# A change to a kernel

A Trainium2 kernel in raw Bass. Each change is traced through the code before it is run; then its result is given, and at the end why.

## The inputs

From the reference program:

~~~python
D_MODEL = 1024
BATCH = 1
SEQ = 256
DEPTH = 2
CHUNK = 64
N_A_LAYERS = max(1, DEPTH // 2)
N_B_LAYERS = DEPTH - N_A_LAYERS
N_HEADS = 16
HEAD_DIM = D_MODEL // N_HEADS
Q_BLOCK = 128
CONV_K = 31
N_EXPERTS = 16
N_GROUPS = 4
EXPERTS_PER_GROUP = N_EXPERTS // N_GROUPS
TOP_K = 2
D_EXPERT = D_MODEL
MOE_BLOCK = 256
ALPHA = (2.0 * DEPTH) ** 0.25
BETA = (8.0 * DEPTH) ** -0.25
LN_EPS = 1e-5
kernel_name = "yoco_conformer_fox_grouped_moe_deepnorm"
_drawn_inputs = setup_inputs
def setup_inputs(seed: int = 0) -> dict:
    key = jax.random.key(seed)
    ks = jax.random.split(key, 32)
    D, H, F, E = D_MODEL, N_HEADS, D_EXPERT, N_EXPERTS
    f32 = jnp.float32
    def nrm(i, shape, scale):
        return jax.random.normal(ks[i], shape, f32) * scale
    w_kvf = jnp.concatenate([
        nrm(20, (D, D), D ** -0.5),
        nrm(21, (D, D), BETA * D ** -0.5),
        nrm(22, (D, H), 0.1 * D ** -0.5)], axis=1)
    return {
        "x": nrm(0, (BATCH, SEQ, D), 1.0),
        "c": nrm(1, (BATCH, D), 1.0),
        "w_ada": nrm(2, (DEPTH, D, 6 * D), 0.1 * D ** -0.5),
        "b_ada": nrm(3, (DEPTH, 6 * D), 0.01),
        "ln_mix_g": 1.0 + nrm(4, (DEPTH, D), 0.02),
        "ln_mix_b": nrm(5, (DEPTH, D), 0.02),
        "ln_ffn_g": 1.0 + nrm(6, (DEPTH, D), 0.02),
        "ln_ffn_b": nrm(7, (DEPTH, D), 0.02),
        "w_pw1": nrm(8, (N_A_LAYERS, D, 2 * D), D ** -0.5),
        "b_pw1": nrm(9, (N_A_LAYERS, 2 * D), 0.01),
        "w_dw": nrm(10, (N_A_LAYERS, CONV_K, 1, D), CONV_K ** -0.5),
        "b_dw": nrm(11, (N_A_LAYERS, D), 0.01),
        "conv_ln_g": 1.0 + nrm(12, (N_A_LAYERS, D), 0.02),
        "conv_ln_b": nrm(13, (N_A_LAYERS, D), 0.02),
        "w_pw2": nrm(14, (N_A_LAYERS, D, D), BETA * D ** -0.5),
        "b_pw2": nrm(15, (N_A_LAYERS, D), 0.01),
        "w_ada_kv": nrm(16, (D, 2 * D), 0.1 * D ** -0.5),
        "b_ada_kv": nrm(17, (2 * D,), 0.01),
        "w_kvf": w_kvf,
        "b_f": 1.0 + 4.0 * jax.random.uniform(ks[23], (H,), f32),
        "w_q": nrm(24, (N_B_LAYERS, D, D), D ** -0.5),
        "w_o": nrm(25, (N_B_LAYERS, D, D), BETA * D ** -0.5),
        "router_w": nrm(26, (D, E), D ** -0.5),
        "router_b": nrm(27, (E,), 0.01),
        "w_gate": nrm(28, (DEPTH, E, D, F), D ** -0.5),
        "w_up": nrm(29, (DEPTH, E, D, F), D ** -0.5),
        "w_down": nrm(30, (DEPTH, E, F, D), BETA * F ** -0.5),
    }
def setup_inputs(seed=0):
    import zlib
    import numpy as np
    out = dict(_drawn_inputs(seed))
    spreads = {}
    factors = {'b_pw1': 3.617, 'conv_ln_g': 3.615, 'b_ada_kv': 4.046}
    for name, (base, spread) in spreads.items():
        noise = np.random.default_rng([zlib.crc32(name.encode()), seed]).standard_normal(out[name].shape)
        drawn = base * np.exp(spread * noise) if base else spread * noise
        out[name] = __import__('jax').numpy.asarray(drawn.astype(out[name].dtype))
    for name, factor in factors.items():
        out[name] = (out[name] * factor).astype(out[name].dtype)
    return out
~~~

## The kernel

This version passes the check below. Parts that the changes do not touch are left out, as marked.

~~~python
import collections
import math
from contextlib import ExitStack
import concourse.bass as bass
from concourse import mybir
F32 = mybir.dt.float32
I32 = mybir.dt.int32
ALU = mybir.AluOpType
ACT = mybir.ActivationFunctionType
AX = mybir.AxisListType
P = 128
BANK = 512
SLOTS = 32
STRIPS = 4
RING = 8
MASKED = -1e30
LN_EPS = 1e-5
def trunk_kernel(nc, x, c, w_ada, b_ada, ln_mix_g, ln_mix_b, ln_ffn_g, ln_ffn_b,
                 w_pw1, b_pw1, w_dw, b_dw, conv_ln_g, conv_ln_b, w_pw2, b_pw2,
                 w_ada_kv, b_ada_kv, w_kvf, b_f, w_q, w_o,
                 router_w, router_b, w_gate, w_up, w_down, out):
    DEPTH, E, D, F = w_gate.shape
    SEQ = x.shape[1]
    TAPS = w_dw.shape[1]
    HEADS = b_f.shape[0]
    HD = D // HEADS
    GROUPS, PER = 4, 4
    TT = SEQ // P
    KD = D // P
    KH = KD // 2
    HALF = D // 2
    PAD = TAPS - 1
    ALPHA = (2.0 * DEPTH) ** 0.25
    assert (D, F, TT, HD, E, DEPTH) == (1024, 1024, 2, 64, GROUPS * PER, 2)
    QUART = D // STRIPS
    NC = QUART // P
    assert HALF == BANK and SLOTS * STRIPS == P
    ROW_BA, ROW_BB, ROW_BDW, ROW_LNG, ROW_LNB = range(TAPS, TAPS + 5)
    NROWS = TAPS + 5
    FOURS = (TAPS + 3) // 4
    SHIFTED = SEQ + 4 * (FOURS - 1)
    ADA_G = 4
# ... lines 43 to 47 left out
    L_ADAKV = L_PW2 + 2
# ... lines 49 to 51 left out
    L_WK = L_ADA1_G1 + ADA_G
    L_WV = L_WK + 2
    L_WQ = L_WV + 2
    L_WO = L_WQ + 2
    L_ADA1_G2 = L_WO + 2
    L_MOE1 = L_ADA1_G2 + ADA_G
    LOADS = L_MOE1 + 6 * E
    EXTRA = 1
    home, earlier, visit, opens = [], [], [], {}
# ... lines 61 to 72 left out
        earlier.append(None if i in opens else last_in.get(s))
# ... lines 74 to 76 left out
    def frees(index):
        experts = sum(min(max(index + 1 - first, 0), 6 * E) for first in (L_MOE0, L_MOE1))
        of_expert = any(first <= index < first + 6 * E for first in (L_MOE0, L_MOE1))
        return of_expert, experts if of_expert else index + 1 - experts
    def halves(w):
        return w.rearrange("(h k p) f -> h p k f", h=2, p=P)
    def long_halves(w):
        return w.rearrange("(h p k) f -> h p k f", h=2, p=P)
# ... lines 85 to 98 left out
    with ctx:
        def sb(name, shape, dt=F32):
            return ctx.enter_context(nc.sbuf_tensor(name, shape, dt))
        def sem(name):
            return ctx.enter_context(nc.semaphore(name))
        def slot(index):
            return ring[:, home[index], :] if home[index] < RING else spare
# ... lines 106 to 121 left out
        before = sb("before", [P, P])
# ... lines 123 to 154 left out
        def part(n, **kw):
            a = work[:, at[0]:at[0] + n]
            at[0] += n
            return a.rearrange(kw["to"], **{k: v for k, v in kw.items() if k != "to"}) if kw else a
        Xg = part(QUART)
        XT = part(QUART, to="p (c s) -> p c s", c=NC)
        hh = part(QUART)
        MOST = SEQ // SLOTS
# ... lines 163 to 165 left out
        G = part(TT * SLOTS, to="p (t s) -> p t s", t=TT)
        GW = [part(TT * P, to="p (t r s) -> p t r s", t=TT, r=STRIPS) for _ in range(2)]
        GWT = part(SEQ)
# ... lines 169 to 175 left out
        U = part(KD * (SEQ + PAD + 1), to="p (k t) -> p k t", k=KD)
        CV = part(KD * SEQ, to="p (k t) -> p k t", k=KD)
        colrows = part(D)
        brow = part(D)
        SG = part(2 * SEQ, to="p (b t) -> p b t", b=2)
# ... lines 181 to 183 left out
        KT = part(KD * SEQ, to="p (k t) -> p k t", k=KD)
        QT = part(KD * SEQ, to="p (k t) -> p k t", k=KD)
        V = part(TT * D, to="p (t d) -> p t d", t=TT)
# ... lines 187 to 191 left out
        PAIRS = HEADS // 2
        Q_AHEAD = 2
        PR = hflat[:, 0:4 * 3 * P].rearrange("p (b r n) -> p b r n", b=2, r=2)
# ... lines 195 to 197 left out
        PRT = [hflat[:, 4 * 3 * P:5 * 3 * P], part(3 * P)]
        assert at[0] <= 7168 - SEQ
        def diagonal(i, s):
            return (QT, KT)[s // 2][:, i, (s % 2) * P:(s % 2 + 1) * P]
        PS = ctx.enter_context(nc.psum_tensor("PS", [P, 8, BANK], F32))
        B_GATE, B_UP, B_Y, B_M = 4, 5, 6, 7
        gate_ps, up_ps, X_ps, XT_ps = (PS[:, b, 0:QUART] for b in (4, 5, 6, 7))
        hhT_ps, y_ps, GWT_ps = (PS[:, b, QUART:2 * QUART] for b in (4, 7, 6))
        def sums(t, s):
            at = QUART * (STRIPS * t + s) if STRIPS == 2 else BANK * s + QUART * t
            return PS[:, at // BANK, at % BANK:at % BANK + QUART]
# ... lines 209 to 261 left out
        G_built = sem("G_built")
        GW_built = sem("GW_built")
        X_summed = sem("X_summed")
        X_copied = sem("X_copied")
        X_turned = sem("X_turned")
        XT_copied = sem("XT_copied")
        gate_half = sem("gate_half")
        gate_done = sem("gate_done")
# ... lines 270 to 281 left out
        G_begun = sem("G_begun")
        GW_begun = sem("GW_begun")
        moved_on = sem("moved_on")
        late_on = sem("late_on")
        combined = sem("combined")
        counted = sem("counted")
# ... lines 288 to 314 left out
        CONV_PE = (5, 6, 7)
        DVE_STEPS = (("u", 0), ("conv", (0,), 0, 11), ("u", 1), ("conv", (0, 1), (11, 0), 9), ("u", 2),
# ... lines 317 to 321 left out
        SHIFTS = 7
        def shifted(n):
            tile = hT[:, :, :].rearrange("p k t -> p (k t)")
            return tile[:, (n % SHIFTS) * SHIFTED:(n % SHIFTS + 1) * SHIFTED]
        def stacks(i):
            tile = hs[:, :, :].rearrange("p t d -> p (t d)")
            return tile[:, (i % 2) * D:(i % 2 + 1) * D].rearrange("p (g m c) -> p g m c", g=4, c=32)
        CONSTS = 26
        COLROWS = 16 * 5
        LATER = 16 * 9
        ROUTER = 16 * 6
        ROWS = 16 * 4
        SPREADS0 = 10
        COUNTED, WEIGHED = 4, 7
# ... lines 336 to 350 left out
            def load_wide(index, w):
                for j in range(ADA_G):
                    load(index + j, w[j])
            def load_pair(index, w):
                for h in range(2):
                    load(index + h, w[h])
            def load_experts(index, l):
                for e in range(E):
                    for m, w in enumerate((gate_h, up_h, down_h)):
                        for h in range(2):
                            load(index + 6 * e + 2 * m + h, w[l * E + e, h])
# ... lines 362 to 378 left out
        def _(pool):
# ... lines 380 to 438 left out
            def pass_tiles_on(l):
                pool.wait_ge(routed, l + 1)
                for e in range(E):
                    blocks = pool.value_load(blocks_i[0:1, e:e + 1], min_val=1, max_val=SEQ // SLOTS)
                    pool.reg_add(n_pool, n_pool, blocks)
                    n = pool.snap(n_pool)
                    for used in (gate_half, gate_done, up_half, up_done, down_half, down_done):
                        pool.wait_ge(used, n)
                        pool.sem_inc(expert_free, 1)
# ... lines 448 to 455 left out
        def _(act):
            def load_bias(tile, w, n, signal):
                for q in range(4):
                    src = w.rearrange("(g q n) -> q g n", g=n, q=4)[q:q + 1]
                    act.dma_start(tile[32 * q:32 * q + 1, :, :], src).then_inc(signal, 16)
# ... lines 461 to 475 left out
            def copy_hT():
                for b in (0, 2):
                    act.wait_ge(h_turned, 4 * turned[0] + b + 1)
                    act.activation(hT[:, 2 * b:2 * b + 2, :], PS[:, b, :].rearrange("p (k t) -> p k t", k=2),
                                   ACT.Copy).then_inc(hT_copied, 1)
                turned[0] += 1
# ... lines 482 to 501 left out
            def moe(l):
                act.wait_ge(lmax_ready, l + 1)
                act.activation(r_ex[:, :, :], r_ex[:, :, :], ACT.Exp).then_inc(lexp_ready, 1)
                def take_x(n):
                    act.wait_ge(X_summed, n + l)
                    act.activation(Xg, X_ps, ACT.Copy).then_inc(X_copied, 1)
                def hidden_of(n, j):
                    act.wait_ge(gate_done, n)
                    act.activation(hh, gate_ps, ACT.Silu).then_inc(sil_ready, 1)
                    take_x(n + 1)
                    act.wait_ge(hh_turned, n)
                    act.activation(hhT_all[:, bass.ds(j * QUART, QUART)], hhT_ps, ACT.Copy).then_inc(hhT_kept, 1)
                def result_of(n, j):
                    act.wait_ge(hhT_kept, n + 1)
                    act.activation(hhT.rearrange("p c s -> p (c s)"), hhT_all[:, bass.ds(j * QUART, QUART)],
                                   ACT.Copy).then_inc(hhT_copied, 1)
                    act.wait_ge(down_done, n)
                    act.activation(yb, y_ps, ACT.Copy).then_inc(yb_copied, 1)
                act.wait_ge(routed, l + 1)
                take_x(act.snap(n_act) + 1)
                for e in range(E):
                    blocks = act.value_load(blocks_i[0:1, e:e + 1], min_val=1, max_val=MOST)
                    with act.Fori(0, blocks) as j:
                        hidden_of(act.snap(n_act) + 1, j)
                        act.reg_add(n_act, n_act, 1)
                    with act.Fori(0, blocks) as j:
                        result_of(act.snap(m_act) + 1, j)
                        act.reg_add(m_act, m_act, 1)
            n_act = ctx.enter_context(act.register("blocks_act"))
# ... lines 531 to 540 left out
            def take_shifted(n):
                act.wait_ge(u_shifted, n + 1)
                if n >= SHIFTS:
                    act.wait_ge(shift_used, n - SHIFTS + 1)
                act.activation(shifted(n), PS[:, 1 + n % 3, 0:SHIFTED], ACT.Copy).then_inc(shift_copied, 1)
            def take_conv(i):
                f = CONV_PE[i]
                act.wait_ge(shift_used, 4 * (i + 1))
                act.activation(CV[:, f, :], PS[:, f, 0:SEQ], ACT.Identity,
                               bias=colv[:, f, ROW_BDW:ROW_BDW + 1]).then_inc(conv_ready, 1)
# ... lines 551 to 579 left out
            def take_q(i):
                act.wait_ge(q_done, i + 1)
                act.activation(QT[:, i, :], PS[:, (i + 1) % 2, SEQ:2 * SEQ], ACT.Copy,
                               scale=float(HD) ** -0.5).then_inc(q_copied, 1)
            def probs(i):
                act.wait_ge(nmax_ready, i + 1)
                if i >= 2:
                    act.wait_ge(p_turned, i - 1)
                for r in range(2):
                    for t in range(TT):
                        bank = 4 + 2 * (i % 2) + r
                        last = act.activation(PR[:, i % 2, r, (0, P)[t]:(P, 3 * P)[t]], PS[:, bank, (0, P)[t]:(P, 3 * P)[t]],
                                              ACT.Exp, bias=nmax[:, i, 2 * r + t:2 * r + t + 1],
                                              accum_out=rsum[:, i, 2 * r + t:2 * r + t + 1])
                last.then_inc(exp_done, 1)
            def take_pT(i):
                act.wait_ge(p_turned, i + 1)
                if i >= 1:
                    act.wait_ge(o_done, i)
                act.activation(PRT[1], PS[:, 3, 0:3 * P], ACT.Copy).then_inc(pT_copied, 1)
            def take_o(i):
                act.wait_ge(o_done, i + 1)
                act.activation(QT[:, i, :], PS[:, i % 2, 0:SEQ], ACT.Copy).then_inc(o_copied, 1)
# ... lines 603 to 622 left out
        def _(pe):
            def quarter(index, k, n):
                return slot(index).rearrange("p (k f) -> p k f", k=n)[:, k, :]
            def arrived(index):
                pe.wait_ge(landed[home[index]], 16 * visit[index])
            owed = [0]
            def behind(ins):
                if owed[0]:
                    ins.then_inc(half_free, owed[0])
                    owed[0] = 0
# ... lines 633 to 647 left out
            def ada(index, bank):
                for j in range(ADA_G):
                    ada_load(index, j, bank)
            spreads = [0]
            def spread_row(row, col=None):
                n = spreads[0]
                if n >= 2:
                    pe.wait_ge(spread_used, n - 1)
                for i in range(2):
                    r, v = row(i)
                    last = pe.matmul(PS[:, 4 + 2 * (n % 2) + i, :], ones[r:r + 1, :], v, start=True, stop=True)
                    if i == 0:
                        behind(last)
                last.then_inc(spread, 1)
                spreads[0] += 1
            def spread_mod(tile, v):
                def row(i):
                    q = 2 * (v % 2) + i
                    return 32 * q, tile[32 * q:32 * q + 1, v // 2, :]
                spread_row(row)
            def spread_ln(r):
                spread_row(lambda i: (32 * r, lnrows[32 * r:32 * r + 1, i * BANK:(i + 1) * BANK]))
            hs_turned = [0]
            def turn_h():
                n = hs_turned[0]
                pe.wait_ge(h_ready, 2 * n + 2)
                for b in range(4):
                    for k in (2 * b, 2 * b + 1):
                        for t in range(TT):
                            last = pe.transpose(PS[:, b, (k % 2) * SEQ + t * P:(k % 2) * SEQ + (t + 1) * P],
                                                hs[:, t, k * P:(k + 1) * P], ident[:, :])
                    last.then_inc(h_turned, 1)
                hs_turned[0] += 1
                pe.wait_ge(hT_copied, 4 * (n + 1))
            def project(index, banks, done=None, chunk_ready=None, rows=hT):
                for h in range(2):
                    arrived(index + h)
                    for kk in range(KH):
                        k = KH * h + kk
                        if chunk_ready is not None:
                            pe.wait_ge(chunk_ready, k + 1)
                        for t in range(TT):
                            for q in range(2):
                                last = pe.matmul(PS[:, banks + 2 * t + q, :], rows[:, k, t * P:(t + 1) * P],
                                                 quarter(index + h, kk, KH)[:, q * BANK:(q + 1) * BANK],
                                                 start=(k == 0), stop=(k == KD - 1 and done is not None))
                                if k == t == q == 0:
                                    behind(last)
                    if h == 0 or done is None:
                        last.then_inc(half_free, 1)
                if done is not None:
                    last.then_inc(done, 1)
                    owed[0] = 1
            def project_T(index, banks, done):
                for h in range(2):
                    arrived(index + h)
                    for kk in range(KH):
                        k = KH * h + kk
                        for f in range(KD):
                            last = pe.matmul(PS[:, banks + f // 2, (f % 2) * SEQ:(f % 2 + 1) * SEQ],
                                             quarter(index + h, kk, KH)[:, f * P:(f + 1) * P], hT[:, k, :],
                                             start=(k == 0 and f % 2 == 0), stop=(k == KD - 1),
                                             skip_group_check=True)
                            if k == f == 0:
                                behind(last)
                    if h == 0:
                        last.then_inc(half_free, 1)
                last.then_inc(done, 1)
                owed[0] = 1
            def norm_spreads(l, which, ada_index=None):
                spread_mod(modv[l], (2, 5)[which])
                if ada_index is not None:
                    pe.wait_ge(y_read, TT * (2 * l + which + 1))
                    ada(ada_index, 0)
                pe.wait_ge(rows_in[l], ROWS)
                spread_ln(2 * which)
                spread_ln(2 * which + 1)
            def moe(index, l):
                for t in range(TT):
                    for k in range(KD):
                        last = pe.matmul(PS[:, B_GATE, t * E:(t + 1) * E], hT[:, k, t * P:(t + 1) * P],
                                         rw[:, k, :], start=(k == 0), stop=(k == KD - 1))
                last.then_inc(logits_done, 1)
                def zero_sums():
                    for b in range(4):
                        behind(pe.matmul(PS[:, b, :], ident[0:1, 1:2].to_broadcast([1, P]), hs[0:1, 0, 0:BANK],
                                         start=True, stop=False, skip_group_check=True))
                if l > 0:
                    zero_sums()
                if l == 0:
                    for j in range(ADA_G // 2):
                        ada_load(L_ADA1_G0, j, B_Y)
                pe.wait_ge(sel_ready, l + 1)
                pe.matmul(PS[:, B_UP, 0:E], before[:, :], r_sel[:, 0, :], start=True, stop=True)
                pe.matmul(PS[:, B_UP, E:2 * E], ones[:, :], r_sel[:, 0, :], start=True, stop=False)
                pe.matmul(PS[:, B_UP, E:2 * E], before[:, :], r_sel[:, 1, :], start=False, stop=True)
                pe.matmul(PS[:, B_M, 0:E], ones[:, :], r_sel[:, 0, :], start=True, stop=False)
                pe.matmul(PS[:, B_M, 0:E], ones[:, :], r_sel[:, 1, :], start=False, stop=True).then_inc(pos_done, 1)
                if l == 0:
                    for j in range(ADA_G // 2, ADA_G):
                        ada_load(L_ADA1_G0, j, B_Y)
                if l == 0:
                    zero_sums()
                    pe.wait_ge(ada_added, 5)
                def sum_x(n):
                    pe.wait_ge(G_built, n + l)
                    for t in range(TT):
                        for q in range(STRIPS):
                            last = pe.matmul(X_ps[SLOTS * q:SLOTS * (q + 1), :], G[:, t, :],
                                             hs[:, t, q * QUART:(q + 1) * QUART], start=(t == 0),
                                             stop=(t == TT - 1), tile_position=(0, SLOTS * q),
                                             skip_group_check=True)
                    last.then_inc(X_summed, 1)
                def turn_x(n):
                    pe.wait_ge(X_copied, n + l)
                    for cc in range(NC):
                        last = pe.transpose(XT_ps[:, cc * P:(cc + 1) * P], Xg[:, cc * P:(cc + 1) * P], ident[:, :])
                    last.then_inc(X_turned, 1)
                def strips(load, h, rows, dst, signal):
                    arrived(load + h)
                    for kk in range(KH):
                        q, cc = divmod(KH * h + kk, NC)
                        for s in range(STRIPS):
                            last = pe.matmul(dst[SLOTS * s:SLOTS * (s + 1), :], rows[:, cc, SLOTS * q:SLOTS * (q + 1)],
                                             quarter(load + h, kk, KH)[:, QUART * s:QUART * (s + 1)],
                                             start=(h == 0 and kk == 0), stop=(h == 1 and kk == KH - 1),
                                             tile_position=(0, SLOTS * s), skip_group_check=True)
                    last.then_inc(signal, 1)
                def turn_hh(n):
                    pe.wait_ge(hh_ready, n)
                    columns = hh.rearrange("s (p c) -> s c p", c=NC)
                    for cc in range(NC):
                        last = pe.transpose(hhT_ps[:, cc * P:(cc + 1) * P], columns[:, cc, :], ident[:, :])
                    last.then_inc(hh_turned, 1)
                def turn_gw(n):
                    pe.wait_ge(GW_built, n)
                    for t in range(TT):
                        last = pe.transpose(GWT_ps[:, t * P:(t + 1) * P],
                                            GW[0][:, t, :, :].rearrange("p r s -> p (r s)"), ident[:, :])
                    last.then_inc(GW_turned, 1)
                def combine(n, closes=False):
                    pe.wait_ge(yb_copied, n)
                    pe.wait_ge(GWT_copied, n)
                    for t in range(TT):
                        for s in range(STRIPS):
                            last = pe.matmul(sums(t, s),
                                      GWT[SLOTS * s:SLOTS * (s + 1), t * P:(t + 1) * P],
                                      yb[SLOTS * s:SLOTS * (s + 1), :], start=False,
                                      stop=(closes and t == TT - 1), tile_position=(SLOTS * s, 0),
                                      skip_group_check=True)
                            if closes and t == TT - 1:
                                last.then_inc(sums_done, 1)
                    if not closes:
                        last.then_inc(combined, 1)
                def hidden_of(n, load):
                    pe.wait_ge(XT_copied, n + l)
                    pe.wait_ge(hhT_kept, n)
                    strips(load, 0, XT, gate_ps, gate_half)
                    strips(load, 1, XT, gate_ps, gate_done)
                    strips(load + 2, 0, XT, up_ps, up_half)
                    strips(load + 2, 1, XT, up_ps, up_done)
                    sum_x(n + 1)
                    turn_hh(n)
                    turn_x(n + 1)
                def result_of(n, load):
                    turn_gw(n)
                    combine(n)
                    pe.wait_ge(hhT_copied, n)
                    strips(load + 4, 0, hhT, y_ps, down_half)
                    strips(load + 4, 1, hhT, y_ps, down_done)
                pe.wait_ge(routed, l + 1)
                sum_x(pe.snap(n_pe) + 1)
                turn_x(pe.snap(n_pe) + 1)
                for e in range(E):
                    blocks = pe.value_load(blocks_i[0:1, e:e + 1], min_val=1, max_val=MOST)
                    with pe.Fori(0, blocks):
                        hidden_of(pe.snap(n_pe) + 1, index + 6 * e)
                        pe.reg_add(n_pe, n_pe, 1)
                    with pe.Fori(0, blocks):
                        result_of(pe.snap(m_pe) + 1, index + 6 * e)
                        pe.reg_add(m_pe, m_pe, 1)
                combine(pe.snap(m_pe) + 1, closes=True)
            n_pe = ctx.enter_context(pe.register("blocks_pe"))
            pe.reg_mov(n_pe, 0)
            m_pe = ctx.enter_context(pe.register("results_pe"))
            pe.reg_mov(m_pe, 0)
            pe.wait_ge(consts, CONSTS)
            pe.wait_ge(c_spread, 1)
            ada_load(L_ADA0_G0, 0, 0)
            ada_load(L_ADA0_G0, 1, 0)
            pe.wait_ge(colrows_in, COLROWS)
            for k in range(KD):
                last = pe.transpose(PS[:, B_Y, k * 40:k * 40 + NROWS], colrows[0:NROWS, k * P:(k + 1) * P],
                                    ident[0:NROWS, 0:NROWS])
            last.then_inc(cols_turned, 1)
            pe.wait_ge(cols_copied, 1)
            for q in range(4):
                for s in range(4):
                    of_shift = colv[:, :, s:TAPS:4]
                    last = pe.matmul(PS[32 * s:32 * s + 32, 1, 64 * q:64 * (q + 1)].rearrange("p (k m) -> p k m", k=KD)[:, :, 0:of_shift.shape[2]],
                                     ident[:, 32 * q:32 * q + 32], of_shift, start=True, stop=True,
                                     tile_position=(0, 32 * s), skip_group_check=True)
            last.then_inc(taps_spread, 1)
            ada_load(L_ADA0_G0, 2, 0)
            ada_load(L_ADA0_G0, 3, 0)
            pe.wait_ge(ada_added, 1)
            spread_mod(modv[0], 1)
            spread_mod(modv[0], 0)
            pe.wait_ge(taps_copied, 3)
            turn_h()
            for f in range(KD):
                for g in range(2):
                    for j in range(4):
                        if f == g == 0:
                            arrived(L_PW1 + j)
                        for kk in range(2):
                            k = 2 * j + kk
                            last = pe.matmul(PS[:, f, g * SEQ:(g + 1) * SEQ],
                                             quarter(L_PW1 + j, kk, 2)[:, g * D + f * P:g * D + (f + 1) * P],
                                             hT[:, k, :], start=(k == 0), stop=(k == KD - 1), skip_group_check=True)
                            if f == KD - 1 and g == 1 and kk == 1 and j < 3:
                                last.then_inc(half_free, 1)
                last.then_inc(u_mm, 1)
            owed[0] = 1
            pe.wait_ge(u_ready, 4)
            ada(L_ADA0_G1, 0)
            def shift_u(i):
                f = CONV_PE[i]
                pe.wait_ge(u_ready, f + 1)
                for q in range(4):
                    n = 4 * i + q
                    if n >= 3:
                        pe.wait_ge(shift_copied, n - 2)
                    for s in range(4):
                        last = pe.matmul(PS[32 * s:32 * s + 32, 1 + n % 3, 0:SHIFTED], ident[:, 32 * q:32 * q + 32],
                                         U[:, f, s:s + SHIFTED], start=True, stop=True, tile_position=(0, 32 * s),
                                         skip_group_check=True)
                    last.then_inc(u_shifted, 1)
            def conv_fours(i):
                f = CONV_PE[i]
                pe.wait_ge(stack_ready, i + 1)
                pe.wait_ge(shift_copied, 4 * i + 4)
                for m in range(FOURS):
                    for q in range(4):
                        last = pe.matmul(PS[32 * q:32 * q + 32, f, 0:SEQ], stacks(i)[:, q, m, :],
                                         shifted(4 * i + q)[:, 4 * m:4 * m + SEQ], start=(m == 0), stop=(m == FOURS - 1),
                                         tile_position=(0, 32 * q), skip_group_check=True)
                        if m == FOURS - 1:
                            last.then_inc(shift_used, 1)
            for i in range(len(CONV_PE)):
                shift_u(i)
                if i >= 1:
                    conv_fours(i - 1)
            conv_fours(len(CONV_PE) - 1)
            for k in range(KD):
                if k == 0:
                    pe.wait_ge(conv_ready, KD)
                last = pe.matmul(PS[:, 4, 0:SEQ], ones_d[:, :], CV[:, k, :], start=(k == 0), stop=(k == KD - 1))
                if k == 0:
                    behind(last)
            last.then_inc(mean_done, 1)
            for k in range(KD):
                pe.wait_ge(sq_ready, k + 1)
                last = pe.matmul(PS[:, 5, 0:SEQ], ones_d[:, :], hflat[:, k * SEQ:(k + 1) * SEQ],
                                 start=(k == 0), stop=(k == KD - 1))
            last.then_inc(var_done, 1)
            ada(L_ADA0_G2, 6)
            pe.wait_ge(ada_added, 2)
            pe.wait_ge(later_in, LATER)
            pe.wait_ge(router_in, ROUTER)
            project(L_PW2, 0, chunk_ready=z_ready)
            for t in range(TT):
                for q in range(2):
                    last = pe.matmul(PS[:, 2 * t + q, :], ones[0:1, :], brow[0:1, q * BANK:(q + 1) * BANK],
# ... lines 922 to 997 left out
            def turn_probs(i):
                pe.wait_ge(p_ready, i + 1)
                if i >= 1:
                    pe.wait_ge(pT_copied, 2 * i)
                for r in range(2):
                    for n in range(3):
                        last = pe.matmul(PS[:, 2 + r, n * P:(n + 1) * P], PR[:, i % 2, r, n * P:(n + 1) * P],
                                         diagonal(i, 2 * r + (0, 1, 1)[n]), start=True, stop=True, skip_group_check=True)
                        if r == n == 0:
                            behind(last)
                last.then_inc(p_turned, 1)
# ... lines 1009 to 1040 left out
        def _(dve):
            chain = [0]
            def link(ins):
                chain[0] += 1
                ins.then_inc(dchain, 1)
                dve.wait_ge(dchain, chain[0])
            turned, adas, spreads, norms, ys = [0], [0], [0], [0], [0]
            def copy_hT():
                for b in (1, 3):
                    dve.wait_ge(h_turned, 4 * turned[0] + b + 1)
                    dve.tensor_copy(hT[:, 2 * b:2 * b + 2, :],
                                    PS[:, b, :].rearrange("p (k t) -> p k t", k=2)).then_inc(hT_copied, 1)
                turned[0] += 1
            def add_ada(tile, g, bank):
                adas[0] += 1
                dve.wait_ge(ada_done, adas[0])
                dve.scalar_tensor_tensor(out=tile[:, g, :], in0=tile[:, g, :], scalar=plus1[:, g:g + 1],
                                         in1=PS[:, bank, :], op0=ALU.add, op1=ALU.add).then_inc(ada_added, 1)
            def spread_banks():
                n = spreads[0]
                dve.wait_ge(spread, n + 1)
                spreads[0] += 1
                b = 4 + 2 * (n % 2)
                return PS[:, b:b + 2, :].rearrange("p b n -> p (b n)")
            def with_row(dst, src, op, done=None):
                row = spread_banks()
                for t in range(TT):
                    last = dve.tensor_tensor(dst[:, t, :], src[:, t, :], row, op)
                    if done is not None:
                        last.then_inc(done, 1)
                if done is not None:
                    return
                last.then_inc(spread_used, 1)
                dve.wait_ge(spread_used, spreads[0])
            def modulate():
                def by_chunk(a):
                    return a.rearrange("s (h p k) -> s h k p", h=2, k=KH)
                def chunks(t):
                    return hs[:, t, :].rearrange("s (h k p) -> s h k p", h=2, k=KH)
# ... lines 1080 to 1092 left out
                ys[0] += 1
                row = spread_banks()
                for t in range(TT):
                    dve.wait_ge(y_read, 2 * (ys[0] - 1) + t + 1)
                    last = dve.tensor_tensor(hs[:, t, :], hs[:, t, :], row, ALU.mult)
                last.then_inc(spread_used, 1)
                dve.wait_ge(spread_used, spreads[0])
                for t in range(TT):
                    last = dve.scalar_tensor_tensor(out=xs[:, t, :], in0=xs[:, t, :], scalar=ALPHA, in1=hs[:, t, :],
                                                    op0=ALU.mult, op1=ALU.add)
                link(last)
                for t in range(TT):
                    for q in range(2):
                        last = dve.bn_stats(stats[:, t, q, :], xs[:, t, q * BANK:(q + 1) * BANK])
                link(last)
                for t in range(TT):
                    dve.bn_aggr(mv[:, t, :], stats[:, t, :, :].rearrange("p q s -> p (q s)")).then_inc(ln_var, 1)
                norms[0] += 2
                dve.wait_ge(ln_sd, norms[0])
                link(dve.reciprocal(rstd[:, :], rstd[:, :]))
                for t in range(TT):
                    last = dve.tensor_scalar(xs[:, t, :], xs[:, t, :], mv[:, t, 0:1], rstd[:, t:t + 1],
                                             ALU.subtract, ALU.mult)
                link(last)
                if ada_next is not None:
                    add_ada(*ada_next, 0)
                with_row(xs, xs, ALU.mult)
                with_row(xs, xs, ALU.add, done)
            def ranks(rank, compared, values, n):
                for d in range(1, n):
                    link(dve.tensor_tensor(compared[:, :, 0:n - d], values[:, :, 0:n - d], values[:, :, d:n], ALU.is_ge))
                    link(dve.tensor_tensor(rank[:, :, d:n], rank[:, :, d:n], compared[:, :, 0:n - d], ALU.add))
                    link(dve.tensor_tensor(rank[:, :, 0:n - d], rank[:, :, 0:n - d], compared[:, :, 0:n - d], ALU.subtract))
            def moe(l):
                lg = PS[:, B_GATE, 0:TT * E].rearrange("p (t e) -> p t e", t=TT)
                dve.wait_ge(logits_done, l + 1)
                link(dve.tensor_tensor(r_p[:, :, :], lg, rbias[:, :].unsqueeze(1).to_broadcast([P, TT, E]), ALU.add))
                link(dve.tensor_reduce(r_s[:, :], r_p[:, :, :], AX.X, ALU.max))
                dve.tensor_tensor(r_ex[:, :, :], r_p[:, :, :], r_s[:, :].unsqueeze(2).to_broadcast([P, TT, E]),
                                  ALU.subtract).then_inc(lmax_ready, 1)
                dve.wait_ge(lexp_ready, l + 1)
                link(dve.tensor_reduce(r_s[:, :], r_ex[:, :, :], AX.X, ALU.add))
                link(dve.reciprocal(r_s[:, :], r_s[:, :]))
                link(dve.tensor_tensor(r_p[:, :, :], r_ex[:, :, :], r_s[:, :].unsqueeze(2).to_broadcast([P, TT, E]), ALU.mult))
                pg = r_p[:, :, :].rearrange("p t (g i) -> p (t g) i", g=GROUPS)
                selg = r_sel[:, :, :].rearrange("p t (g i) -> p (t g) i", g=GROUPS)
                wg = r_w[:, :, :].rearrange("p t (g i) -> p (t g) i", g=GROUPS)
                link(dve.tensor_copy(r_rk[:, :, :], later[:, :, :]))
                ranks(r_rk, r_c, pg, PER)
                link(dve.tensor_scalar(selg, r_rk[:, :, :], 2.0, None, ALU.is_lt))
                link(dve.tensor_tensor(wg, pg, selg, ALU.mult))
                link(dve.tensor_reduce(r_gs[:, :, :].rearrange("p t g -> p (t g)"), wg, AX.X, ALU.add))
                link(dve.tensor_copy(r_gr[:, :, :], later[:, 0:TT, :]))
                ranks(r_gr, r_gc, r_gs, GROUPS)
                link(dve.tensor_scalar(r_gs[:, :, :], r_gr[:, :, :], 1.0, None, ALU.is_lt))
                gb = r_gs[:, :, :].rearrange("p t g -> p (t g)").unsqueeze(2).to_broadcast([P, 2 * GROUPS, PER])
                dve.tensor_tensor(selg, selg, gb, ALU.mult).then_inc(sel_ready, 1)
                link(dve.tensor_tensor(wg, wg, gb, ALU.mult))
                link(dve.tensor_reduce(r_s[:, :], r_w[:, :, :], AX.X, ALU.add))
                link(dve.reciprocal(r_s[:, :], r_s[:, :]))
                link(dve.tensor_tensor(r_wn[:, :, 0:E], r_w[:, :, :], r_s[:, :].unsqueeze(2).to_broadcast([P, TT, E]), ALU.mult))
                dve.memset(GWT, 0.0).then_inc(none_pending, 1)
                if l == 0:
                    dve.memset(yb, 0.0).then_inc(none_pending, 1)
                dve.wait_ge(none_pending, 2 + l)
                if l == 0:
                    dve.sem_inc(yb_copied, 1)
                    dve.sem_inc(GWT_copied, 1)
                    dve.sem_inc(hhT_kept, 1)
                dve.wait_ge(pos_done, l + 1)
                dve.wait_ge(sel_ready, l + 1)
                link(dve.tensor_tensor(r_over[:, :, :], PS[:, B_M, 0:E].unsqueeze(2).to_broadcast([P, E, SEQ // SLOTS]),
                                       limits[:, :].unsqueeze(1).to_broadcast([P, E, SEQ // SLOTS]), ALU.is_gt))
                link(dve.tensor_reduce(r_n[:, :], r_over[:, :, :], AX.X, ALU.add))
                dve.tensor_copy(blocks_i[:, :], r_n[0:1, :]).then_inc(counted, 1)
                link(dve.tensor_tensor(r_before[:, :, :], ahead[:, :, :],
                                       r_n[:, :].unsqueeze(1).to_broadcast([P, E, E]), ALU.mult))
                link(dve.tensor_reduce(r_start[:, :], r_before[:, :, :], AX.X, ALU.add))
                link(dve.scalar_tensor_tensor(out=r_pos[:, :, :],
                                              in0=PS[:, B_UP, 0:TT * E].rearrange("p (t e) -> p t e", t=TT), scalar=1.0,
                                              in1=r_start[:, :].unsqueeze(1).to_broadcast([P, TT, E]),
                                              op0=ALU.add, op1=ALU.add))
                link(dve.tensor_tensor(r_pos[:, :, :], r_pos[:, :, :], r_sel[:, :, :], ALU.mult))
                dve.tensor_reduce(place[0][:, :], r_pos[:, :, :], AX.X, ALU.max).then_inc(counted, 1)
                dve.tensor_reduce(place[1][:, :], r_pos[:, :, :], AX.X, ALU.add).then_inc(counted, 1)
                dve.wait_ge(counted, COUNTED * l + 3)
                dve.tensor_tensor(place[1][:, :], place[1][:, :], place[0][:, :], ALU.subtract).then_inc(counted, 1)
                dve.wait_ge(counted, COUNTED * (l + 1))
                dve.sem_inc(routed, 1)
                def build_G(n):
                    for t in range(TT):
                        last = dve.tensor_scalar(G[:, t, :], slots[:, :], place[0][:, t:t + 1], None, ALU.is_equal)
                    last.then_inc(G_begun, 1)
                    dve.wait_ge(G_begun, n + l)
                    for t in range(TT):
                        last = dve.scalar_tensor_tensor(out=G[:, t, :], in0=slots[:, :], scalar=place[1][:, t:t + 1],
                                                        in1=G[:, t, :], op0=ALU.is_equal, op1=ALU.add)
                    last.then_inc(G_built, 1)
                def build_GW(n):
                    every = slots[:, :].unsqueeze(1).to_broadcast([P, STRIPS, SLOTS])
                    for i in range(2):
                        for t in range(TT):
                            last = dve.tensor_scalar(GW[i][:, t, :, :], every, late[i][:, t:t + 1], share[i][:, t:t + 1],
                                                     ALU.is_equal, ALU.mult)
                    last.then_inc(GW_begun, 1)
                    dve.wait_ge(GW_begun, n)
                    dve.tensor_tensor(GW[0], GW[0], GW[1], ALU.add).then_inc(GW_built, 1)
                def take_xT(n):
                    dve.wait_ge(X_turned, n + l)
                    dve.tensor_copy(XT.rearrange("p c s -> p (c s)"), XT_ps).then_inc(XT_copied, 1)
                def hidden_of(n):
                    for i in range(2):
                        last = dve.tensor_scalar(place[i][:, :], place[i][:, :], float(SLOTS), None, ALU.subtract)
                    last.then_inc(moved_on, 1)
                    dve.wait_ge(moved_on, n)
                    build_G(n + 1)
                    dve.wait_ge(up_done, n)
                    dve.wait_ge(sil_ready, n)
                    dve.tensor_tensor(hh, hh, up_ps, ALU.mult).then_inc(hh_ready, 1)
                    take_xT(n + 1)
                def result_of(n):
                    build_GW(n)
                    for i in range(2):
                        last = dve.tensor_scalar(late[i][:, :], late[i][:, :], float(SLOTS), None, ALU.subtract)
                    last.then_inc(late_on, 1)
                    dve.wait_ge(late_on, n)
                    dve.wait_ge(GW_turned, n)
                    dve.wait_ge(combined, n)
                    dve.tensor_copy(GWT, GWT_ps).then_inc(GWT_copied, 1)
                build_G(dve.snap(n_dve) + 1)
                if l == 0:
                    add_ada(modv[1], 0, B_Y)
                dve.tensor_tensor(r_hit[:, :, :], r_pos[:, :, :],
                                  place[0][:, :].unsqueeze(2).to_broadcast([P, TT, E]), ALU.is_equal).then_inc(weighed, 1)
                dve.wait_ge(weighed, WEIGHED * l + 1)
                dve.tensor_tensor(r_hit[:, :, :], r_hit[:, :, :], r_wn[:, :, :], ALU.mult).then_inc(weighed, 1)
                dve.wait_ge(weighed, WEIGHED * l + 2)
                dve.tensor_reduce(share[0][:, :], r_hit[:, :, :], AX.X, ALU.add).then_inc(weighed, 1)
                dve.tensor_tensor(r_wn[:, :, :], r_wn[:, :, :], r_hit[:, :, :], ALU.subtract).then_inc(weighed, 1)
                dve.wait_ge(weighed, WEIGHED * l + 4)
                dve.tensor_reduce(share[1][:, :], r_wn[:, :, :], AX.X, ALU.add).then_inc(weighed, 1)
                for i in range(2):
                    dve.tensor_copy(late[i][:, :], place[i][:, :]).then_inc(weighed, 1)
                dve.wait_ge(weighed, WEIGHED * (l + 1))
                take_xT(dve.snap(n_dve) + 1)
                for e in range(E):
                    blocks = dve.value_load(blocks_i[0:1, e:e + 1], min_val=1, max_val=MOST)
                    with dve.Fori(0, blocks):
                        hidden_of(dve.snap(n_dve) + 1)
                        dve.reg_add(n_dve, n_dve, 1)
                    with dve.Fori(0, blocks):
                        result_of(dve.snap(m_dve) + 1)
                        dve.reg_add(m_dve, m_dve, 1)
            n_dve = ctx.enter_context(dve.register("blocks_dve"))
            dve.reg_mov(n_dve, 0)
            m_dve = ctx.enter_context(dve.register("results_dve"))
            dve.reg_mov(m_dve, 0)
            dve.memset(U[:, :, 0:PAD], 0.0)
            link(dve.memset(U[:, :, PAD + SEQ:PAD + SEQ + 1], 0.0))
            dve.wait_ge(consts, CONSTS)
            dve.wait_ge(c_acted, 1)
            dve.tensor_copy(crep[:, :, :], cact[:, :].unsqueeze(2).to_broadcast([P, KD, 32])).then_inc(c_spread, 1)
            dve.wait_ge(cols_turned, 1)
            dve.tensor_copy(colv[:, :, :], PS[:, B_Y, 0:KD * 40].rearrange("p (k r) -> p k r", r=40)[:, :, 0:NROWS]).then_inc(cols_copied, 1)
            dve.wait_ge(taps_spread, 1)
            spread4 = PS[:, 1, 0:4 * 64].rearrange("p (g k m) -> p g k m", g=4, k=KD)
            dve.tensor_copy(taps4[:, :, :, 0:FOURS - 1], spread4[:, :, :, 0:FOURS - 1]).then_inc(taps_copied, 1)
            dve.tensor_copy(taps4[0:96, :, :, FOURS - 1:FOURS], spread4[0:96, :, :, FOURS - 1:FOURS]).then_inc(taps_copied, 1)
            dve.memset(taps4[96:P, :, :, FOURS - 1:FOURS], 0.0).then_inc(taps_copied, 1)
            dve.wait_ge(mod0_in, 16 * 4)
            add_ada(modv[0], 0, 0)
            dve.wait_ge(x_in, 16 * TT)
            modulate()
            copy_hT()
            dve.wait_ge(cols_copied, 1)
            tap_done = {}
            for step, f, *taps in DVE_STEPS:
                if step == "u":
                    dve.wait_ge(sig_ready, f + 1)
                    dve.scalar_tensor_tensor(out=U[:, f, PAD:PAD + SEQ], in0=PS[:, f, 0:SEQ],
                                             scalar=colv[:, f, ROW_BA:ROW_BA + 1], in1=SG[:, f % 2, :],
                                             op0=ALU.add, op1=ALU.mult).then_inc(u_ready, 1)
                    continue
                first, count = taps
                first = (first,) if isinstance(first, int) else first
                for i in range(count):
                    for fc, j0 in zip(f, first):
                        j = j0 + i
                        if j == 0:
                            dve.wait_ge(u_ready, fc + 1)
                            ins = dve.tensor_scalar(CV[:, fc, :], U[:, fc, 0:SEQ], colv[:, fc, 0:1],
                                                    colv[:, fc, ROW_BDW:ROW_BDW + 1], ALU.mult, ALU.add)
                        else:
                            dve.wait_ge(dchain, tap_done[fc])
                            ins = dve.scalar_tensor_tensor(out=CV[:, fc, :], in0=U[:, fc, j:j + SEQ],
                                                           scalar=colv[:, fc, j:j + 1], in1=CV[:, fc, :],
                                                           op0=ALU.mult, op1=ALU.add)
                        if j < TAPS - 1:
                            chain[0] += 1
                            tap_done[fc] = chain[0]
                            ins.then_inc(dchain, 1)
                        else:
                            ins.then_inc(conv_ready, 1)
            add_ada(modv[0], 1, 0)
            dve.wait_ge(later_in, LATER)
            dve.wait_ge(router_in, ROUTER)
            dve.wait_ge(conv_ready, KD)
            dve.wait_ge(mean_done, 1)
            for k in range(KD):
                dve.tensor_tensor(CV[:, k, :], CV[:, k, :], PS[:, 4, 0:SEQ], ALU.subtract).then_inc(cen_ready, 1)
            dve.wait_ge(cen_ready, KD)
            dve.wait_ge(csd_ready, 1)
            link(dve.reciprocal(crstd, crstd))
            for k in range(KD):
                dve.tensor_tensor(CV[:, k, :], CV[:, k, :], crstd, ALU.mult).then_inc(cnorm_ready, 1)
            add_ada(modv[0], 2, 6)
            close_sublayer((modkv, 0))
            modulate()
            copy_hT()
            moe(0)
            close_sublayer((modv[1], 1))
            modulate()
            copy_hT()
            modulate()
            for t in range(TT):
                for q in range(2):
                    dve.wait_ge(v_done, 1)
                    dve.tensor_copy(V[:, t, q * BANK:(q + 1) * BANK], PS[:, 4 + 2 * t + q, :]).then_inc(v_copied, 1)
            dve.wait_ge(f_done, 1)
            link(dve.tensor_scalar(fz[0:HEADS, :], PS[0:HEADS, 0, 0:SEQ], bf[:, 0:1], None, ALU.add))
            link(dve.tensor_scalar(fe[0:HEADS, :], fz[0:HEADS, :], -1.0, None, ALU.mult))
            dve.tensor_tensor(fe[0:HEADS, :], fe[0:HEADS, :], fz[0:HEADS, :], ALU.max).then_inc(fz_ready, 1)
            dve.wait_ge(fln_ready, 1)
            dve.scalar_tensor_tensor(out=fl[0:HEADS, :], in0=fz[0:HEADS, :], scalar=0.0, in1=fe[0:HEADS, :],
                                     op0=ALU.min, op1=ALU.subtract).then_inc(logf_ready, 1)
            copy_hT()
            dve.wait_ge(logf_turned, 1)
            dve.memset(nfc, 0.0).then_inc(nfc_zeroed, 1)
            dve.wait_ge(nfc_zeroed, 1)
            dve.tensor_copy(ltok, PS[:, 2, 0:TT * HEADS].rearrange("p (t h) -> p t h", t=TT)).then_inc(ltok_copied, 1)
            dve.wait_ge(fcum_done, 1)
            for r in (0, HD):
                last = dve.tensor_scalar(nfc[r:r + HEADS, :], PS[r:r + HEADS, 3, 0:SEQ], -1.0, None, ALU.mult)
            last.then_inc(fcum_copied, 1)
            def row_max(i):
                dve.wait_ge(s_done, i + 1)
                for r in range(2):
                    for t in range(TT):
                        where = PS[:, 4 + 2 * (i % 2) + r, (0, P)[t]:(P, 3 * P)[t]]
                        mask = cmask2[:, 1 - t:2, :].rearrange("p b n -> p (b n)")
                        last = dve.tensor_tensor_reduce(out=where, in0=where, in1=mask, scale=1.0, scalar=MASKED,
                                                        op0=ALU.add, op1=ALU.max, accum_out=rmax[:, i, 2 * r + t:2 * r + t + 1])
                link(last)
                dve.tensor_scalar(nmax[:, i, :], rmax[:, i, :], -1.0, None, ALU.mult).then_inc(nmax_ready, 1)
            def diagonals(i):
                dve.wait_ge(exp_done, i + 1)
                link(dve.reciprocal(rinv[:, i, :], rsum[:, i, :]))
                for n in range(4):
                    last = dve.tensor_scalar(diagonal(i, n), ident[:, :], rinv[:, i, n:n + 1], None, ALU.mult)
                last.then_inc(p_ready, 1)
            def copy_pT(i):
                dve.wait_ge(p_turned, i + 1)
                if i >= 1:
                    dve.wait_ge(o_done, i)
                dve.tensor_copy(PRT[0], PS[:, 2, 0:3 * P]).then_inc(pT_copied, 1)
# ... lines 1358 to 1368 left out
_INS = ["x", "c", "w_ada", "b_ada", "ln_mix_g", "ln_mix_b", "ln_ffn_g", "ln_ffn_b",
# ... lines 1370 to 1372 left out
def kernel(**inputs):
# ... lines 1374 to 1379 left out
    for name in _INS:
        a = _np.ascontiguousarray(inputs[name])
        arrays[f"in_{name}_dram"] = a
        args.append(nc.dram_tensor(f"in_{name}_dram", a.shape, _mybir.dt.from_np(a.dtype), kind="ExternalInput").ap())
    shape = arrays["in_x_dram"].shape
    args.append(nc.dram_tensor("out_0_dram", shape, _mybir.dt.float32, kind="ExternalOutput").ap())
# ... lines 1386 to 1389 left out
~~~

## The check

Each version is built for the chip and then run in the instruction-level simulator with its race detector on. The run must end, and the outputs must be finite and agree with the reference within bounds. A version can fail by a data race, a semaphore race, a deadlock, NaN or inf, wrong values, a read of memory that it has not written, or a refusal by the build. The simulator fills memory that was never written with NaN and refuses most reads of bytes that still belong to an earlier tile.

## Change 1, to the kernel above

~~~diff
--- before.py
+++ after.py
@@ -780,7 +780,7 @@
                         last = pe.transpose(hhT_ps[:, cc * P:(cc + 1) * P], columns[:, cc, :], ident[:, :])
                     last.then_inc(hh_turned, 1)
                 def turn_gw(n):
-                    pe.wait_ge(GW_built, n)
+                    pe.wait_ge(GW_built, n + l)
                     for t in range(TT):
                         last = pe.transpose(GWT_ps[:, t * P:(t + 1) * P],
                                             GW[0][:, t, :, :].rearrange("p r s -> p (r s)"), ident[:, :])
@@ -1195,7 +1195,7 @@
                             last = dve.tensor_scalar(GW[i][:, t, :, :], every, late[i][:, t:t + 1], share[i][:, t:t + 1],
                                                      ALU.is_equal, ALU.mult)
                     last.then_inc(GW_begun, 1)
-                    dve.wait_ge(GW_begun, n)
+                    dve.wait_ge(GW_begun, n + l)
                     dve.tensor_tensor(GW[0], GW[0], GW[1], ALU.add).then_inc(GW_built, 1)
                 def take_xT(n):
                     dve.wait_ge(X_turned, n + l)
@@ -1211,14 +1211,14 @@
                     dve.tensor_tensor(hh, hh, up_ps, ALU.mult).then_inc(hh_ready, 1)
                     take_xT(n + 1)
                 def result_of(n):
-                    build_GW(n)
                     for i in range(2):
                         last = dve.tensor_scalar(late[i][:, :], late[i][:, :], float(SLOTS), None, ALU.subtract)
                     last.then_inc(late_on, 1)
-                    dve.wait_ge(late_on, n)
                     dve.wait_ge(GW_turned, n)
                     dve.wait_ge(combined, n)
                     dve.tensor_copy(GWT, GWT_ps).then_inc(GWT_copied, 1)
+                    dve.wait_ge(late_on, n)
+                    build_GW(n + 1)
                 build_G(dve.snap(n_dve) + 1)
                 if l == 0:
                     add_ada(modv[1], 0, B_Y)
@@ -1235,6 +1235,7 @@
                     dve.tensor_copy(late[i][:, :], place[i][:, :]).then_inc(weighed, 1)
                 dve.wait_ge(weighed, WEIGHED * (l + 1))
                 take_xT(dve.snap(n_dve) + 1)
+                build_GW(dve.snap(m_dve) + 1)
                 for e in range(E):
                     blocks = dve.value_load(blocks_i[0:1, e:e + 1], min_val=1, max_val=MOST)
                     with dve.Fori(0, blocks):
~~~

### Trace

1. The hunks in order.
 - `turn_gw`: the PE wait on `GW_built` goes from n to n + l. It guards the read of `GW[0]` and the write of `GWT_ps` (bank 6).
 - `build_GW`: the DVE self-wait on `GW_begun` goes from n to n + l.
 - `result_of`: the build of block n at the head goes. `build_GW(n + 1)` comes last, and the `late_on` wait moves from before `GW_turned` to just before that build.
 - Before the expert loop, `build_GW(dve.snap(m_dve) + 1)` is added after `take_xT`. Shapes and PSUM places are unchanged.

2. `GW_begun` and `GW_built` counts. Suppose layer 0 runs N blocks. Builds are 1 (prologue), then 2..N+1 inside the results, so both counters end at N+1. In layer 0 the waits with l = 0 ask for n at build n, which that build's own increment reaches. In layer 1 `m_dve` is N, so the prologue calls n = N+1 and waits for N+2, the value after its own increment. With N = 20: counters 21, then 22 and wait 22. A middle layer 1 block, n = 25, waits for 26. The offset matches.

3. PE side in layer 1. Could `turn_gw(N+1)` be let through by the spare build of layer 0? It waits for `GW_built` N+2, and only N+1 increments exist until the layer 1 prologue's `tensor_tensor`. It cannot take the stale block. DVE is the only incrementer.

4. Values. Block 1 must see undecremented `late`. The prologue reads `late` after `dve.wait_ge(weighed, WEIGHED * (l + 1))`, which also covers `share`. Result 1 subtracts 32, and the build of block 2 sees one subtraction. At result n there have been n subtractions within the layer, as block n+1 needs. Hidden loops between the results change `place`, not `late` or `share`, so a block held across experts stays right.

5. Same-engine hazards. The Trainium skill (VectorE page) says the DRAIN does not make a same-engine read-after-write safe. Subtraction to build: `dve.wait_ge(late_on, n)` now stands directly before `build_GW(n + 1)`, and `late_on` has no spare increment, so n is exact in both layers. Build to subtraction is a write after a read: `build_GW` waited on `GW_begun`, whose increment comes with the last of four in-order readers. The final `tensor_tensor` reads only `GW`, so the next subtraction does not touch its inputs.

6. Does the build of n+1 overwrite `GW[0]` while PE transposes block n? `dve.wait_ge(GW_turned, n)` precedes the copy and the build. `GW_turned` increments once per block, with no offset, from the last transpose; it also implies that block n's sum completed, since PE waited for it.

7. `GWT` and bank 6. `dve.wait_ge(combined, n)` still precedes the copy to `GWT`. The closing combine does not increment `combined`, and the closing `yb_copied` and `GWT_copied` counts are untouched. XT and GWT transposes in bank 6 keep their PE order and their DVE waits.

8. Deadlock. The prologue build waits only on its own `GW_begun`. In a result, DVE needs `GW_turned` n, PE needs block n's build, and that build was issued in the previous result or the prologue. For n = 1 it is the prologue, ahead of every loop. Across experts DVE enters hidden work after the build, and PE's hidden work asks nothing of `GW`. No cycle appears.

9. The spare build at a layer's end follows `GWT_copied`, so PE may already close the sums and ACT may read them. Does someone overwrite its `work` bytes? KT and QT share that region of `work` (of the two only QT the bytes of `GW`), but their projections need `hT`, which needs later DVE work from `modulate`, and the DVE queue is strict FIFO. A load landing in `work` or `spare` at this point would hang on `load` and on lines left out; none is printed. At the end of layer 1 the spare build reads finite values that nobody uses.

10. Layer 1 prologue against the unread spare sum: both are DVE writes to `GW`, with many linked, waited-on DVE instructions between. Earlier users of the region (CV, QT) are finished: `close_sublayer` and routing come after them. Every element of both `GW` tiles is rewritten before PE reads `GW[0]`, so no unwritten memory is met.

11. Weighing: counts, values and lifetimes all agree. The riskiest new access is the rewrite of `GW[0]` for n+1, closed by `dve.wait_ge(GW_turned, n)`; the residual doubt is the spare build's overlap with hidden-line users of `work`. The forecast is a pass.

Verdict before the run: it passes the check (chance of passing: 90 in 100).

### Result

The version failed with a data race.

~~~text
PsumBankConflict: PSUM bank conflict (core 0): PE WRITE(PS) and the earlier DVE READ(PS) both use PSUM bank 7, partitions 0-31, and nothing orders them: the earlier instruction is DVE instruction #293 and engine PE is only synchronized with DVE instructions through #292.
Prior Instruction I-11097 : DVE TensorCopy wait:S[X_turned]>=R[DVE_tmp_11088] out=[dt.float32@work_set+256:[[9216, 128], [1, 256]]] in=[dt.float32@PS_set+3584:[[4096, 128], [1, 256]]]  update:S[XT_copied]++1
Current Instruction I-4498 :  PE Matmult wait:S[landed6]>=64 out=[dt.float32@PS_set+3840:[[4096, 32], [1, 256]]] in=[dt.float32@ring_set+24576:[[32768, 128], [1, 256]], dt.float32@work_set+2816:[[9216, 128], [1, 32]]] start_tensor_calc=True stop_tensor_calc=False tile_size=(128, 32) tile_position=(0, 0) 
~~~

## Trying a fix

The message sets DVE #293, the `take_xT` copy from `XT_ps` (PS+3584, bank 7, columns 0-255), against a PE matmul starting `y_ps` (PS+3840, same bank, columns 256-511). PE is ordered only through DVE #292. Each hidden block ends with `take_xT(n + 1)`, after the `hh_ready` multiply that `turn_hh(n)` awaits. Formerly the expert's first `turn_gw` waited for a `GW_built` increment issued after that copy. The new `build_GW(n + 1)` and prologue build supply the count before the hidden loop. `GWT_copied` at n counts the seed plus n-1 copies, so it does not cover the read either. PE needs its own wait: after hidden block n, `XT_copied` totals n + 1 + l. Ending `hidden_of` with it covers every result loop and keeps the early build; other banks keep their waits.

~~~diff
--- before.py
+++ after.py
@@ -810,4 +810,5 @@
                     turn_hh(n)
                     turn_x(n + 1)
+                    pe.wait_ge(XT_copied, n + 1 + l)
                 def result_of(n, load):
                     turn_gw(n)
~~~

PE now sees the copy complete before writing `y_ps`, including the last copy before a result loop. The count is the one the next `hidden_of` already awaits: n + l at n + 1. No deadlock is expected, because DVE's copy needs `X_turned`, issued by `turn_x(n + 1)` just before the wait, and the next increment needs a later `turn_x`. The remaining risk is another ordering lost with the late build, especially around the spare build and left-out lines. Chance of passing: 88 in 100.

The patched version passed the check.

The run confirms that the `XT_copied` wait closes the conflict and the check found no second fault behind it; the patched version was not run on a chip. It is a cure, and the early build stays. It also holds an expert's first `turn_gw` and `combine`, which do not touch bank 7, behind the last `take_xT`, as the old wait on `GW_built` did. Within a layer, the wait opening the next `hidden_of` now repeats it.

## Why change 1 failed

The rule is the Trainium skill's, on its PSUM page: two engines may not touch one bank and quadrant at the same time, even at disjoint columns. Before the change the order of DVE's queue protected these lines: `build_GW(n)` opened `result_of`, behind the copy, so one count served both `GW[0]` and bank 7. The page describes `PSUM_COLLISION` and wrong reads on a chip, so an overlap would do harm; its occurrence there was not run.

The trace in hindsight. Step 7 went wrong. It says "XT and GWT transposes in bank 6 keep their PE order and their DVE waits". The line `gate_ps, up_ps, X_ps, XT_ps = (PS[:, b, 0:QUART] for b in (4, 5, 6, 7))` puts `XT_ps` in bank 7, and the next line puts `y_ps` beside it. `GWT_ps` shares bank 6 with `X_ps`.

Step 1 lists only the read of `GW[0]` and the write of `GWT_ps` as what PE's wait on `GW_built` guards, and step 11 accordingly looks for the risk in `GW[0]` and in `work`. Steps 2, 3 and 6 recount `GW_built` and `GW_turned` correctly, but no step asks what else that wait had ordered.

Listing the DVE instructions ahead of the old `build_GW(n)` in an expert's first result would have shown the hidden loop's last `take_xT`. In the failing version PE's only printed wait on `XT_copied` stands at the head of `hidden_of`, and the call that would cover this copy comes after these results, or, for the last expert of layer 1, not at all.

Step 9's "KT and QT share that region" rests in part on allocation lines that are left out, and the failure does not depend on it.

To carry over. When a producer step is moved earlier in an engine's queue, list every instruction it used to follow there, and check that consumers waiting on its semaphore did not rely on that for any other memory that they touch: the same bytes in SBUF, or the same bank and quadrant in PSUM, disjoint columns included.
